# A change to a kernel

A Trainium2 kernel in Tile. Each change is traced through the code before it is run; then its result is given, and at the end why.

## The inputs

From the reference program:

~~~python
D_MODEL = 1024
BATCH = 1
SEQ = 1024
DEPTH = 1
ATTN_HEAD_DIM = 64
ATTN_HEADS = D_MODEL // ATTN_HEAD_DIM
ATTN_KV_HEADS = ATTN_HEADS // 4
ATTN_GROUP = ATTN_HEADS // ATTN_KV_HEADS
WINDOW = 128
MLSTM_HEADS = 8
MLSTM_V_DIM = D_MODEL // MLSTM_HEADS
MLSTM_QK_DIM = MLSTM_V_DIM // 2
MLSTM_CHUNK = 64
CONV_WIDTH = 4
GATE_SOFTCAP = 15.0
D_FF = ((8 * D_MODEL // 3 + 127) // 128) * 128
FFN_RESIDUAL_WEIGHT = 0.5
NORM_EPS = 1e-6
SZ_AQ = ATTN_HEADS * ATTN_HEAD_DIM
SZ_AK = ATTN_KV_HEADS * ATTN_HEAD_DIM
SZ_AV = ATTN_KV_HEADS * ATTN_HEAD_DIM
SZ_MQ = MLSTM_HEADS * MLSTM_QK_DIM
SZ_MK = MLSTM_HEADS * MLSTM_QK_DIM
SZ_MV = MLSTM_HEADS * MLSTM_V_DIM
SZ_MO = MLSTM_HEADS * MLSTM_V_DIM
SZ_MI = MLSTM_HEADS
SZ_MF = MLSTM_HEADS
SZ_GATES = 2 * D_MODEL
F_OFFSET = SPLIT_POINTS[7]
IN_WIDTH = SPLIT_POINTS[8] + SZ_GATES
kernel_name = "hybrid_swa_mlstm_macaron_block"
_drawn_inputs = setup_inputs
def setup_inputs(seed: int = 0) -> dict:
    key = jax.random.key(seed)
    ks = jax.random.split(key, 24)
    f32 = jnp.float32
    def dense(k, fan_in, fan_out):
        return jax.random.normal(k, (DEPTH, fan_in, fan_out), f32) * fan_in ** -0.5
    def gain(k, shape):
        return 1.0 + 0.05 * jax.random.normal(k, shape, f32)
    b_in = 0.02 * jax.random.normal(ks[7], (DEPTH, IN_WIDTH), f32)
    f_bias = jnp.linspace(3.0, 6.0, MLSTM_HEADS, dtype=f32)
    b_in = b_in.at[:, F_OFFSET:F_OFFSET + SZ_MF].add(f_bias)
    return {
        "x": jax.random.normal(ks[0], (BATCH, SEQ, D_MODEL), f32),
        "ffn1_norm": gain(ks[1], (DEPTH, D_MODEL)),
        "ffn1_w_gate": dense(ks[2], D_MODEL, D_FF),
        "ffn1_w_up": dense(ks[3], D_MODEL, D_FF),
        "ffn1_w_down": dense(ks[4], D_FF, D_MODEL),
        "mix_norm": gain(ks[5], (DEPTH, D_MODEL)),
        "w_in": dense(ks[6], D_MODEL, IN_WIDTH),
        "b_in": b_in,
        "attn_sinks": 0.5 * jax.random.normal(ks[8], (DEPTH, ATTN_HEADS), f32),
        "mlstm_conv": jax.random.normal(ks[9], (DEPTH, CONV_WIDTH, SZ_MQ + SZ_MK), f32) * CONV_WIDTH ** -0.5,
        "mlstm_head_norm": gain(ks[10], (DEPTH, MLSTM_HEADS, MLSTM_V_DIM)),
        "w_proj_attn": dense(ks[11], SZ_AQ, D_MODEL),
        "w_proj_mlstm": dense(ks[12], SZ_MV, D_MODEL),
        "w_out": dense(ks[13], D_MODEL, D_MODEL),
        "ffn2_norm": gain(ks[14], (DEPTH, D_MODEL)),
        "ffn2_w_gate": dense(ks[15], D_MODEL, D_FF),
        "ffn2_w_up": dense(ks[16], D_MODEL, D_FF),
        "ffn2_w_down": dense(ks[17], D_FF, D_MODEL),
        "final_norm": gain(ks[18], (D_MODEL,)),
    }
def setup_inputs(seed=0):
    import zlib
    import numpy as np
    out = dict(_drawn_inputs(seed))
    spreads = {}
    factors = {'attn_sinks': 23.659, 'mlstm_head_norm': 4.208, 'ffn2_norm': 3.009}
    for name, (base, spread) in spreads.items():
        noise = np.random.default_rng([zlib.crc32(name.encode()), seed]).standard_normal(out[name].shape)
        drawn = base * np.exp(spread * noise) if base else spread * noise
        out[name] = __import__('jax').numpy.asarray(drawn.astype(out[name].dtype))
    for name, factor in factors.items():
        out[name] = (out[name] * factor).astype(out[name].dtype)
    return out
~~~

## The kernel

This version passes the check below. Parts that the changes do not touch are left out, as marked.

~~~python
from contextlib import ExitStack
import numpy as np
import concourse.bacc as bacc
import concourse.bass as bass
import concourse.tile as tile
from concourse import mybir
from concourse._compat import with_exitstack
from concourse.bass_utils import run_bass_kernel_spmd
F32 = mybir.dt.float32
R32 = mybir.dt.float32r
AF = mybir.ActivationFunctionType
OP = mybir.AluOpType
AX = mybir.AxisListType
PSUM = bass.MemoryType.PSUM
D = 1024
KT = D // 128
S = 1024
HS = S // 2
FT = 2816 // 128
GROUPS = (6, 6, 5, 5)
UNIT = D
EPS = 1e-6
NEG = -1e30
NF = 42
AV_K = (slice(0, 3), slice(3, 6), slice(6, 8))
ATT_US = 1.5
GATE_US = 5.2
LM_US = 2.6
G1_FILL = (range(0, 1), range(1, 3), range(3, 5), range(5, 8))
ATT_FILL = (range(0, 6), range(6, 8))
T_AQ, T_AK, T_MQ, T_MK, T_MO, T_G = 0, 8, 10, 14, 18, 26
class Weights:
    def __init__(self, nc, pool):
        self.nc, self.pool = nc, pool
        self.plan, self.raw, self.parts = [], {}, {}
        self.loaded = self.split = self.whole = self.next = 0
        self.pool_copies = False
    def load_to(self, n):
        while self.loaded < min(n, len(self.plan)):
            key, src = self.plan[self.loaded]
            a, b = src.shape[1:]
            raw = self.pool.tile([128, UNIT], F32, name="wraw", bufs=2)
            v = raw[:, :a * b].rearrange("p (a b) -> p a b", b=b)
            self.nc.sync.dma_start(v, src)
            self.raw[self.loaded] = v
            self.loaded += 1
    def hi_to(self, n):
        n = min(n, len(self.plan))
        self.load_to(n)
        while self.split < n:
            v = self.raw.pop(self.split)
            a, b = v.shape[1:]
            hi = self.pool.tile([128, UNIT], R32, name="whi", bufs=4)
            hv = hi[:, :a * b].rearrange("p (a b) -> p a b", b=b)
            if self.pool_copies:
                self.nc.gpsimd.tensor_copy(hv, v)
            else:
                self.nc.scalar.activation(hv, v, AF.Copy)
            self.parts[self.split] = (hv, v)
            self.split += 1
    def split_to(self, n):
        n = min(n, len(self.plan))
        self.hi_to(n)
        while self.whole < n:
            hv, v = self.parts[self.whole]
            a, b = v.shape[1:]
            lo = self.pool.tile([128, UNIT], R32, name="wlo", bufs=4)
            lv = lo[:, :a * b].rearrange("p (a b) -> p a b", b=b)
            self.nc.vector.tensor_sub(lv, v, hv.bitcast(F32))
            self.parts[self.whole] = (hv, lv)
            self.whole += 1
            self.load_to(self.whole + 2)
    def mid(self):
        self.split_to(self.split)
    def get(self, key, ahead=2):
        i = self.next
        assert self.plan[i][0] == key, (self.plan[i][0], key)
        self.next += 1
        self.split_to(i + ahead)
        self.hi_to(i + 1 + ahead)
        return self.parts.pop(i)
@with_exitstack
def layer(ctx, tc, I, out):
    nc = tc.nc
    ctx.enter_context(tc.manual_schedule())
    consts = ctx.enter_context(tc.tile_pool(name="consts", bufs=1))
    slots = ctx.enter_context(tc.tile_pool(name="slots", bufs=1))
    wpool = ctx.enter_context(tc.tile_pool(name="wpool", bufs=1))
    dram = ctx.enter_context(tc.tile_pool(name="dram", bufs=1, space=bass.MemoryType.DRAM))
    W = Weights(nc, wpool)
    def plan_ffn(n):
        gu, dn = I[f"gu{n}"], I[f"dn{n}"]
        f0 = 0
        for g, G in enumerate(GROUPS):
            for f in range(f0, f0 + G):
                for w in range(2):
                    W.plan.append(((n, "gu", f, w), gu[f, :, w]))
            for r in range(2 if g == len(GROUPS) - 1 else 1):
                for d in range(KT):
                    W.plan.append(((n, "dn", g, d), dn[d, :, f0:f0 + G]))
            f0 += G
    def plan_tile(t):
        W.plan.append((("in", t), I["win"][t]))
    def plan_mv(t):
        for k in range(2):
            W.plan.append((("mv", t, k), I["wmv"][t, k]))
    def plan_mix():
        for k in range(3):
            W.plan.append((("av", k), I["wav"][:, AV_K[k]]))
        for p in range(2):
            plan_tile(T_AK + p)
# ... lines 112 to 116 left out
        for d in range(KT):
            W.plan.append((("pa", d), I["wpa"][d]))
        plan_tile(T_MO), plan_tile(T_MO + 1)
        plan_tile(T_MQ + 1), plan_tile(T_MK + 1), plan_mv(1)
# ... lines 121 to 127 left out
        for w in ("pm", "wo"):
            for d in range(KT):
                W.plan.append(((w, d), I["w" + w][d]))
    plan_ffn(1)
    plan_mix()
    plan_mix()
    plan_ffn(2)
    def const(name, shape, dt=F32):
        return consts.tile(shape, dt, name=name)
    gains = const("gains", [128, 4, KT])
    nc.scalar.dma_start(gains, I["gains"])
    mean = const("mean", [128, 2])
    nc.vector.memset(mean, 1.0 / D)
    mhalf = const("mhalf", [128, 8])
    nc.vector.memset(mhalf, -0.5)
    ident = const("ident", [128, 128])
    iot = slots.tile([128, 16 * HS], F32, name="s2")
    iot, iot2 = iot[:, :256], iot[:, 256:512]
    nc.gpsimd.iota(iot, pattern=[[1, 256]], base=0, channel_multiplier=-1, allow_small_or_imprecise_dtypes=True)
    nc.vector.tensor_scalar(ident, iot[:, :128], 0.0, None, op0=OP.is_equal)
    xd = dram.tile([2, 128, KT, HS], F32, name="xd")
    def late_consts():
        def cc(name, shape, dt=F32):
            return const(name, [128] + shape, dt)
        binf = cc("binf", [NF])
        nc.scalar.dma_start(binf, I["binf"])
        bav = cc("bav", [272])
        nc.scalar.dma_start(bav, bass.AP(tensor=I["bav"].tensor, offset=I["bav"].offset, ap=[[0, 128], [1, 272]]))
        sink = cc("sink", [16])
        nc.scalar.dma_start(sink, bass.AP(tensor=I["sinks"].tensor, offset=I["sinks"].offset, ap=[[0, 128], [1, 16]]))
        conv = cc("conv", [8, 4])
        nc.scalar.dma_start(conv, I["conv"])
        hgain = cc("hgain", [8])
        nc.scalar.dma_start(hgain, I["hgain"])
        bhalf = cc("bhalf", [NF])
        nc.vector.tensor_scalar(bhalf, binf, 0.5, None, op0=OP.mult)
        identr = cc("identr", [128], R32)
        amask = cc("amask", [2, 256])
        lmask = cc("lmask", [128], R32)
        selr = cc("selr", [8], R32)
        self_ = cc("self", [8])
        j0, j1 = iot, iot2
        nc.vector.tensor_copy(identr, ident)
        nc.vector.tensor_scalar(lmask, j0[:, :128], 0.0, NEG, op0=OP.is_lt, op1=OP.mult)
        nc.vector.tensor_scalar(j1, j0, 0.0, None, op0=OP.is_gt)
        nc.vector.scalar_tensor_tensor(j1, j0, 128.0, j1, op0=OP.is_le, op1=OP.mult)
        nc.vector.tensor_scalar(amask[:, 0], j1, -1.0, -NEG, op0=OP.add, op1=OP.mult)
        nc.vector.tensor_copy(amask[:, 1], amask[:, 0])
        nc.vector.memset(amask[:, 1, :128], NEG)
        nc.vector.tensor_copy(self_, ident[:, 0:8])
        for q in range(1, 4):
            nc.vector.tensor_add(self_, self_, ident[:, 32 * q:32 * q + 8])
        nc.vector.tensor_copy(selr, self_)
        psel = cc("psel", [4, 2, 64], R32)
        nc.vector.tensor_copy(psel, self_.rearrange("p (t s) -> p t s", s=2)[:, :, :, None].to_broadcast([128, 4, 2, 64]))
        gmask = cc("gmask", [4])
        gsel = cc("gsel", [8])
        gselT = cc("gselT", [4, 8])
        nc.vector.tensor_reduce(gmask, ident[:, :32].rearrange("p (c h) -> p c h", c=4), axis=AX.X, op=OP.add)
        nc.vector.tensor_add(gsel, ident[:, 0:8], ident[:, 8:16])
        for q in range(2, 4):
            nc.vector.tensor_add(gsel, gsel, ident[:, 8 * q:8 * q + 8])
        nc.vector.tensor_copy(gselT, ident[:, None, 0:8].to_broadcast([128, 4, 8]))
        kh = dram.tile([128, 4, 2, 128], F32, name="kh")
        vh = dram.tile([128, 4, 128], F32, name="vh")
        return binf, bav, sink, conv, hgain, bhalf, identr, amask, lmask, selr, psel, gmask, gsel, gselT, kh, vh
    def nbufs(p):
        return 2 if p in two else 4
    two = []
    bg = []
    def pump():
        for g in list(bg):
            try:
                next(g)
            except StopIteration:
                bg.remove(g)
    def drain():
        while bg:
            pump()
    def stats(pool, acc, x, first):
        sq = pool.tile([128, HS], F32, name="nsq", bufs=nbufs(pool))
        nc.scalar.activation(acc if first else sq, x, AF.Square)
        if not first:
            nc.vector.tensor_add(acc, acc, sq)
    def rstd_of(pool, psum, acc):
        ps = psum.tile([128, 4, 2], F32, name="mm")
        for b in range(4):
            nc.tensor.matmul(ps[:, b], acc[:, 128 * b:128 * b + 128], mean, start=True, stop=True)
        v = pool.tile([128, 4], F32, name="nv", bufs=1)
        nc.vector.tensor_scalar(v, ps[:, :, 0], EPS, None, op0=OP.add)
        nc.gpsimd.tensor_tensor(v, v, mhalf[:, :4], op=OP.pow)
        yield
        ps = psum.tile([128, HS], F32, name="mm")
        for b in range(4):
            nc.tensor.transpose(ps[:, 128 * b:128 * b + 128], v[:, b:b + 1].to_broadcast([128, 128]), ident)
        r = pool.tile([128, HS], F32, name="nr", bufs=1)
        nc.scalar.activation(r, ps, AF.Copy)
        yield r
    def norm(pool, psum, xs, which, H, acc=None):
        if acc is None:
            acc = pool.tile([128, HS], F32, name="nacc", bufs=2)
            for k in range(KT):
                stats(pool, acc, xs(k), k == 0)
                if k % 2:
                    yield
        for r in rstd_of(pool, psum, acc):
            yield
        prev = None
        for k in range(KT + 1):
            if k < KT:
                t = pool.tile([128, HS], F32, name="nsq", bufs=nbufs(pool))
                nc.vector.scalar_tensor_tensor(t, xs(k), gains[:, which, k:k + 1], r, op0=OP.mult, op1=OP.mult)
                nc.scalar.activation(H[:, k, 0], t, AF.Copy)
            if prev is not None:
                eng = nc.gpsimd if k % 2 else nc.vector
                eng.tensor_sub(H[:, k - 1, 1], prev, H[:, k - 1, 0].bitcast(F32))
            prev = t
            yield
    def slot(i, shape, dt=R32):
        return slots.tile([128] + shape, dt, name=f"s{i}")
    def mm3(ps, hi, lo, xh, xl, first, last):
        nc.tensor.matmul(ps, hi, xh, start=first, stop=False)
        nc.tensor.matmul(ps, hi, xl, start=False, stop=False)
        nc.tensor.matmul(ps, lo, xh, start=False, stop=last)
    def ffn(n, pool, psum, X, H, done):
        gs0 = 0
        for g, G in enumerate(GROUPS):
            ga = slot(2 if n == 1 else 1, [4, 2, S])
            gb = pool.tile([128, 2, 2, S], R32, name="gb", bufs=1)
            def gv(i):
                return ga[:, i] if i < 4 else gb[:, i - 4]
            for i in range(G):
                f = gs0 + i
                pp = {}
                wt = [W.get((n, "gu", f, 0))]
                order = [(0, 0), (0, 1), (1, 0), (1, 1)]
                head = g == 0 and i == 0
                if head:
                    wt.append(W.get((n, "gu", f, 1)))
                    order = [(0, 0), (1, 0), (0, 1), (1, 1)]
                    for h in range(2):
                        for w in range(2):
                            pp[w, h] = psum.tile([128, HS], F32, name="mm")
                        for k in range(KT):
                            for w in range(2):
                                hi, lo = wt[w]
                                mm3(pp[w, h], hi[:, k], lo[:, k], H[h][:, k, 0], H[h][:, k, 1], k == 0, k == KT - 1)
                            pump()
                            pump()
                        drain()
                        if h == 0:
                            W.mid()
                for w, h in order:
                    if w == len(wt):
                        wt.append(W.get((n, "gu", f, 1)))
                    hi, lo = wt[w]
                    if not head:
                        ps = psum.tile([128, HS], F32, name="mm")
                        for k in range(KT):
                            mm3(ps, hi[:, k], lo[:, k], H[h][:, k, 0], H[h][:, k, 1], k == 0, k == KT - 1)
                        W.mid()
                        pp[w, h] = ps
                    ps = pp[w, h]
                    if w == 0:
                        t = pool.tile([128, HS], F32, name="nsq", bufs=4)
                        nc.scalar.activation(t, ps, AF.Tanh, scale=0.5)
                        nc.vector.scalar_tensor_tensor(t, t, 1.0, ps, op0=OP.add, op1=OP.mult)
# ... lines 295 to 303 left out
            for halves in (((0,), (1,)) if last else ((0, 1),)):
                for d in range(KT):
                    hi, lo = W.get((n, "dn", g, d))
                    ps = {h: psum.tile([128, HS], F32, name="mm") for h in halves}
                    def go(i, h):
                        x = gv(i)[:, :, h * HS:(h + 1) * HS]
                        mm3(ps[h], hi[:, i], lo[:, i], x[:, 0], x[:, 1], i == 0, i == G - 1)
                    for h in halves:
                        for i in range(G - 1):
                            go(i, h)
                    W.mid()
                    for h in halves:
                        go(G - 1, h)
# ... lines 317 to 321 left out
                    if last:
                        pump()
            gs0 += G
    with ExitStack() as c1:
        pool = c1.enter_context(tc.tile_pool(name="ffn1", bufs=1, reuse_waits="tile"))
        psum = c1.enter_context(tc.tile_pool(name="ps1", bufs=8, space=PSUM, reuse_waits="tile"))
        X = pool.tile([128, KT, S], F32, name="X")
        def xs(h):
            return lambda k: X[:, k, h * HS:(h + 1) * HS]
        for k in range(KT):
            nc.sync.dma_start(X[:, k, :HS], I["x"][0, :, k])
        W.load_to(2)
        for k in range(KT):
            nc.sync.dma_start(X[:, k, HS:], I["x"][1, :, k])
        H = [slot(0, [KT, 2, HS]), slot(1, [KT, 2, HS])]
        first = norm(pool, psum, xs(0), 0, H[0])
        for _ in range(4):
            next(first)
        W.split_to(2)
        for _ in first:
            pass
        bg.append(norm(pool, psum, xs(1), 0, H[1]))
        Hm = []
        def done1(d, h):
            nc.sync.dma_start(xd[h, :, d], X[:, d, h * HS:(h + 1) * HS])
            if h == 0:
                if d == 0:
                    Hm.append(slot(0, [KT, 2, HS]))
                    Hm.append(pool.tile([128, HS], F32, name="nacc", bufs=2))
                stats(pool, Hm[1], X[:, d, :HS], d == 0)
                if d == KT - 1:
                    bg.append(norm(pool, psum, xs(0), 1, Hm[0], acc=Hm[1]))
        (binf, bav, sink, conv, hgain, bhalf, identr, amask, lmask, selr, psel, gmask, gsel, gselT, kh,
         vh) = late_consts()
        ffn(1, pool, psum, X, H, done1)
        drain()
        Hcur = Hm[0]
    c2 = ExitStack()
    pool = c2.enter_context(tc.tile_pool(name="mix", bufs=1, reuse_waits="tile"))
    psum = c2.enter_context(tc.tile_pool(name="psm", bufs=3, space=PSUM, reuse_waits="tile"))
    def mc(name, shape, dt=F32):
        return pool.tile([128] + shape, dt, name=name)
    m0 = pool.tile([128, KT, HS], F32, name="m0", bufs=1)
    hist = mc("hist", [8, 3])
    nc.gpsimd.memset(hist, 0.0)
    C = mc("C", [4, 2, 130])
    nc.gpsimd.memset(C, 0.0)
    GR = mc("GR", [HS], R32)
    nc.gpsimd.memset(GR.bitcast(F32), 0.0)
    mst = mc("mst", [1])
    nc.gpsimd.memset(mst[:8], 0.0)
    cols = mc("cols", [3, 4, 8])
    decc = mc("decc", [4, 4])
    def gemm(key, src, ev):
        hi, lo = W.get(key)
        ps = psum.tile([128, HS], F32, name="mm")
        for k in range(KT):
            mm3(ps, hi[:, k], lo[:, k], src[:, k, 0], src[:, k, 1], k == 0, k == KT - 1)
            if k == 3:
                W.mid()
                yield 2.6
        later = ev(ps)
        yield 2.6
        if later:
            deferred.append(later)
    deferred = []
    def mix(hf, sH, sO, sQ, H, m0):
        queue = []
        state = {"cur": None, "debt": 0.0}
        def step():
            if state["cur"] is None:
                if not queue:
                    return None
                key, g = queue.pop(0)
                state["cur"] = (key, g)
            try:
                t = next(state["cur"][1])
                while t and deferred:
                    deferred.pop(0)()
                pump()
                return t
            except StopIteration:
                done.add(state["cur"][0])
                state["cur"] = None
                return 0.0
        done = set()
        def fill(us):
            state["debt"] += us
            while state["debt"] > 0:
                t = step()
                if t is None:
                    state["debt"] = 0.0
                    return
                state["debt"] -= t
        def ensure(*keys):
            for key in keys:
                while key not in done:
                    assert step() is not None, key
            while deferred:
                deferred.pop(0)()
        def add(key, g):
            queue.append((key, g))
        def ev_k(p):
            def ev(ps):
                b = binf[:, T_AK + p:T_AK + p + 1]
                for s in range(2):
                    r = slice(64 * s, 64 * s + 64)
# ... lines 429 to 436 left out
                if hf == 0:
                    nc.sync.dma_start(kh[:, 2 * p:2 * p + 2], K[:, :, :, HS:].bitcast(F32))
            return ev
        def ev_q(j):
            def ev(ps):
                b = binf[:, j:j + 1]
                for s in range(2):
                    r = slice(64 * s, 64 * s + 64)
                    ro = slice(64 * (1 - s), 64 * (1 - s) + 64)
                    nc.scalar.activation(QS[r, s, j % 4], ps[r], AF.Identity, bias=b[r])
                    nc.vector.scalar_tensor_tensor(QS[ro, s, j % 4], ps[r], b[r], QS[r, s, j % 4].bitcast(F32),
                                                   op0=OP.add, op1=OP.subtract)
            return ev
        def ev_tanh(t, dst):
            def ev(ps):
                nc.scalar.activation(dst, ps, AF.Tanh, bias=bhalf[:, t:t + 1], scale=0.5)
            return ev
        def av_task():
            parts = [W.get(("av", k), ahead=2 if k < 2 else 1) for k in range(3)]
            for b in range(4):
                ps = psum.tile([128, 272], F32, name="mm")
# ... lines 458 to 464 left out
                z = zt[:, b]
                nc.vector.tensor_add(z, ps, bav)
                v = z[:, :256].rearrange("p (u d) -> p u d", d=64)
                o = VS[:, 1 + b]
                nc.scalar.activation(o[:, :, :64], v, AF.Copy)
                nc.vector.tensor_sub(o[:, :, 64:], v, o[:, :, :64].bitcast(F32))
                nc.vector.tensor_copy(zz[:, :, b], z[:, 256:].rearrange("p (g h) -> p g h", g=2))
                W.mid()
                yield 2.8
        def mv_task(t, V):
            bmv = pool.tile([128, 256], F32, name="bmv", bufs=1)
            nc.sync.dma_start(bmv, bass.AP(tensor=I["bmv"].tensor, offset=I["bmv"].offset + 256 * t,
                                           ap=[[0, 128], [1, 256]]))
            parts = [W.get(("mv", t, k)) for k in range(2)]
            nc.gpsimd.memset(V[:, :, :, 128:], 1.0)
            for b in range(4):
                ps = psum.tile([128, 256], F32, name="mm")
# ... lines 482 to 488 left out
                nc.vector.tensor_add(V[:, b, :, :128], ps.rearrange("p (h v) -> p h v", v=128),
                                     bmv.rearrange("p (h v) -> p h v", v=128))
                W.mid()
                yield 2.6
        def ev_conv(kind, t, dst):
            tile_ = (T_MQ if kind == 0 else T_MK) + t
            w = conv[:, 4 * kind + t]
            hs = hist[:, 4 * kind + t]
            def ev(ps):
                z = pool.tile([128, 3 + HS], F32, name="zb", bufs=1)
                nc.gpsimd.tensor_copy(z[:, :3], hs)
                nc.scalar.activation(z[:, 3:], ps, AF.Identity, bias=binf[:, tile_:tile_ + 1])
                nc.vector.tensor_scalar(dst, z[:, 0:HS], w[:, 0:1], None, op0=OP.mult)
                for j in range(1, 4):
                    nc.vector.scalar_tensor_tensor(dst, z[:, j:j + HS], w[:, j:j + 1], dst, op0=OP.mult, op1=OP.add)
                nc.gpsimd.tensor_copy(hs, z[:, HS:])
                def later():
                    th = z[:, :HS]
                    nc.scalar.activation(th, dst, AF.Tanh, scale=0.5)
                    nc.vector.scalar_tensor_tensor(dst, th, 1.0, dst, op0=OP.add, op1=OP.mult)
                return later
            return ev
        def gating(xp):
            def row(i):
                return sc[:32, 128 * i:128 * i + 128]
            def small(i):
                return sc[:, 14 * 128 + 8 * i:14 * 128 + 8 * i + 8]
            pz = xp.tile([128, 2, 128], F32, name="ag", tag="po")
            for i in range(2):
# ... lines 518 to 540 left out
            d1, d2 = small(0)[:32, :4], small(1)[:32, :4]
            nc.vector.tensor_scalar(d1, gmask[:32], cum[:, 127:], None, op0=OP.mult)
            nc.vector.tensor_scalar(d2, gmask[:32], L[:, 127:], None, op0=OP.mult)
            yield
            pr = xp.tile([128, 2, 4], F32, name="ag", tag="po")
            nc.tensor.matmul(pr[:8, 0], gsel[:32], d1, start=True, stop=True)
            nc.tensor.matmul(pr[:8, 1], gsel[:32], d2, start=True, stop=True)
            yield
            rec = small(2)[:8].rearrange("p (i c) -> p i c", i=2)
# ... lines 550 to 559 left out
            pb = xp.tile([128, 4], F32, name="ag", tag="po")
            nc.tensor.matmul(pb[:32], gselT[:8].rearrange("p c h -> p (c h)"), mp[:, :4], start=True, stop=True)
            yield
            mc_, nme = small(6)[:32, 0:1], small(6)[:32, 1:2]
            nc.vector.scalar_tensor_tensor(d1, pb[:32], 1.0, gmask[:32], op0=OP.mult, op1=OP.mult, accum_out=mc_)
            nc.vector.tensor_scalar(M, L, mc_, None, op0=OP.max)
            nc.vector.tensor_scalar(nM, M, -1.0, None, op0=OP.mult)
# ... lines 567 to 571 left out
            pc = xp.tile([128, 3, 4, 8], F32, name="ag", tag="po")
            for i, r in enumerate((a, em, wk)):
                nc.tensor.transpose(pc[:, i].rearrange("p c h -> p (c h)"), r, ident[:32, :32])
            pd = xp.tile([128, 4, 4], F32, name="ag", tag="pt")
            for t in range(4):
                nc.tensor.matmul(pd[:, t], psel[:8, t].rearrange("p s d -> p (s d)").bitcast(F32), dec,
                                 start=True, stop=True)
            yield
            nc.vector.tensor_copy(cols, pc)
            nc.vector.tensor_copy(decc, pd)
            for i, r in enumerate((nM, wi)):
                pg = xp.tile([128, HS], F32, name="ag", tag=("po", "pt")[i])
                for c in range(4):
                    nc.tensor.matmul(pg[:8, 128 * c:128 * c + 128], ident[:32, 8 * c:8 * c + 8], r, start=True, stop=True)
                yield
                b = 64 * i
# ... lines 588 to 591 left out
        def attn_rounds(xp, ap, blocks, gate, Ob):
            st = {}
            def scores(i):
                u, n = blocks[i]
                p, s = divmod(u, 2)
                ps = xp.tile([128, 4, 256], F32, name="sc", tag="sc")
                for j in range(4):
                    q = QS[:, s, j, 128 * n:128 * n + 128]
                    nc.tensor.matmul(ps[:, j], q, K[:, s, 0, 128 * n:128 * n + 256], start=j % 2 == 0, stop=False,
                                     skip_group_check=True)
                    nc.tensor.matmul(ps[:, j], q, K[:, s, 1, 128 * n:128 * n + 256], start=False, stop=j % 2 == 1,
                                     skip_group_check=True)
                st[i] = ps
            def soft(i):
                u, n = blocks[i]
                ps = st[i]
                P = ap.tile([128, 4, 256], F32, name="P", bufs=3)
                mk = amask[:, 1 if (hf == 0 and n == 0) else 0]
                m = ap.tile([128, 4, 4], F32, name="am", bufs=3)
                sk = sink[:, 4 * u:4 * u + 4]
# ... lines 612 to 618 left out
            def expo(i):
                P, m = st[i]
                for j in range(4):
                    nc.scalar.activation(P[:, j], P[:, j], AF.Exp, bias=m[:, 0, j:j + 1], accum_out=m[:, 2, j:j + 1])
                nc.scalar.activation(m[:, 1], m[:, 1], AF.Exp)
            def scale(i):
                P, m = st[i]
                nc.vector.tensor_add(m[:, 2], m[:, 2], m[:, 1])
                nc.vector.reciprocal(m[:, 3], m[:, 2])
                nc.gpsimd.tensor_tensor(P[:, :2], P[:, :2], m[:, 3, :2][:, :, None].to_broadcast([128, 2, 256]),
                                        op=OP.mult)
                for j in range(2, 4):
                    nc.vector.tensor_scalar(P[:, j], P[:, j], m[:, 3, j:j + 1], None, op0=OP.mult)
            def flip(i):
                P, m = st[i]
                pt = xp.tile([128, 2, 4, 128], F32, name="pt", tag="pt")
                for b in range(2):
                    for j in range(4):
                        nc.tensor.transpose(pt[:, b, j], P[:, j, 128 * b:128 * b + 128], ident)
                T = (PTh, ap.tile([128, 2, 4, 128], R32, name="PT", bufs=1))
                st[i] = (pt, T)
            def flip_hi(i):
                pt, T = st[i]
                for b in range(2):
                    nc.scalar.activation(T[0][:, b], pt[:, b], AF.Copy)
            def flip_lo(i):
                pt, T = st[i]
                for b in range(2):
                    nc.vector.tensor_sub(T[1][:, b], pt[:, b], T[0][:, b].bitcast(F32))
                st[i] = T
            def pv(i):
                u, n = blocks[i]
                T = st[i]
                po = xp.tile([128, 4, 128], F32, name="po", tag="po")
                for b in range(2):
                    for x in range(2):
                        nc.tensor.matmul(po, VS[:, n + b, u], T[x][:, b], start=b == 0 and x == 0, stop=b == 1 and x == 1)
                t = ap.tile([128, 4, 128], F32, name="ot", bufs=1)
                st[i] = (po, t)
            def out_a(i):
                po, t = st[i]
                nc.scalar.activation(t[:64], po[64:], AF.Copy)
            def out_b(i):
                po, t = st[i]
                r = slice(64 * (blocks[i][0] % 2), 64 * (blocks[i][0] % 2) + 64)
                nc.vector.tensor_add(t[r], po[:64], t[:64])
            def out_c(i):
                u, n = blocks[i]
                p, s = divmod(u, 2)
                po, t = st.pop(i)
                r = slice(64 * s, 64 * s + 64)
                if not Ob:
                    Ob.append(slot(sO, [KT, 2, HS]))
                o = Ob[0][r, 4 * p:4 * p + 4, :, 128 * n:128 * n + 128]
                nc.gpsimd.tensor_copy(o[:, :, 0], t[r])
                nc.gpsimd.tensor_sub(o[:, :, 1], t[r], o[:, :, 0].bitcast(F32))
            N = len(blocks)
            for i in range(N + 4):
                def at(k, *fs):
                    if 0 <= i - k < N and blocks[i - k] is not None:
                        for f in fs:
                            f(i - k)
# ... lines 681 to 704 left out
        def lm_weights(xp, lp, t):
            q, k, V = lm[t]
            def bank(shape):
                return xp.tile([128] + shape, F32, name="lm", tag="lm")
            Wt = lp.tile([128, 2, 4, 128], F32, name="Wt", bufs=2)
            qw = lp.tile([128, HS], F32, name="qw", bufs=2)
            kw = lp.tile([128, 4, 2, 64], F32, name="kw", bufs=2)
# ... lines 712 to 732 left out
            for h in range(2):
                r = slice(64 * h, 64 * h + 64)
                ps = bank([4, 128])
                for c in range(4):
                    nc.tensor.matmul(ps[:, c], k[r, 128 * c:128 * c + 128], q[r, 128 * c:128 * c + 128],
                                     start=c == 0, stop=c == 3, skip_group_check=True)
                yield
                nc.vector.scalar_tensor_tensor(Wt[:, h], ps, 1.0 / 32.0, Wt[:, h], op0=OP.mult, op1=OP.mult)
        def lm_state(xp, lp, t):
            q, k, V = lm[t]
            Wt, qw, kw = wts[t]
            def bank(shape):
                return xp.tile([128] + shape, F32, name="lm", tag="lm")
            ensure(("mv", t))
            y = lp.tile([128, 4, 2, 130], F32, name="y", bufs=1)
            den = lp.tile([128, 4, 4, 2], F32, name="den", bufs=1)
            sq = lp.tile([128, HS], F32, name="hr", bufs=1)[:, :128]
            for c in range(4):
                first = hf == 0 and c == 0
                last = hf == 1 and c == 3
                tk = slice(128 * c, 128 * c + 128)
                if not last:
                    pu = bank([2, 130])
                    nc.tensor.matmul(pu, kw[:, c], V[:, c], start=True, stop=True)
                pn = bank([2, 130])
                if not first:
                    nc.tensor.matmul(pn, qw[:, tk], C[:, t], start=True, stop=False, skip_group_check=True)
                for h in range(2):
                    nc.tensor.matmul(pn[:, h], Wt[:, h, c], V[:, c, h], start=first and h == 0, stop=h == 1,
                                     skip_group_check=True)
                yield
                for h in range(0 if last else 2):
                    r = slice(64 * h, 64 * h + 64)
                    if first:
                        nc.vector.tensor_copy(C[r, t, h], pu[r, h])
                    else:
# ... lines 769 to 771 left out
                for h in range(2):
                    nc.scalar.activation(sq, pn[:, h, :128], AF.Square, accum_out=den[:, 1, c, h:h + 1])
                yield
            if t < 2:
# ... lines 776 to 783 left out
            f = den[:, 3].rearrange("p c h -> p (c h)")
            nc.gpsimd.tensor_tensor(f, den[:, 1].rearrange("p c h -> p (c h)"), mhalf, op=OP.pow)
            yield
            nc.vector.tensor_mul(den[:, 3], den[:, 3], den[:, 2])
# ... lines 788 to 791 left out
            for h in range(2):
# ... lines 793 to 798 left out
                r = lp.tile([128, HS], F32, name="hr", bufs=1)
                nc.vector.scalar_tensor_tensor(r, mg[0][:, hd], 1.0, py.rearrange("p c t -> p (c t)"),
                                               op0=OP.add, op1=OP.mult)
                g = hgain[:, hd:hd + 1]
                nc.scalar.activation(HM[:, hd, 0], r, AF.Copy, scale=g)
                nc.vector.scalar_tensor_tensor(HM[:, hd, 1], r, g, HM[:, hd, 0].bitcast(F32),
                                               op0=OP.mult, op1=OP.subtract)
        def pair_inputs(p):
            if hf:
                nc.gpsimd.dma_start(K[:, :, :, :128], kh[:, 2 * p:2 * p + 2])
            elif p == 0:
                nc.gpsimd.memset(K[:, :, :, :128].bitcast(F32), 0.0)
            add(("ak", p), gemm(("in", T_AK + p), H, ev_k(p)))
            for j in range(4 * p, 4 * p + 4):
                add(("aq", j), gemm(("in", T_AQ + j), H, ev_q(j)))
            for j in ATT_FILL[p]:
                add(("g0", j), gemm(("in", T_G + j), H, ev_tanh(T_G + j, m0[:, j])))
        lm = {}
        def add_qkv(t, p):
            q = p.tile([128, HS], F32, name="lq", bufs=1)
            k = p.tile([128, HS], F32, name="lk", bufs=1)
            V = p.tile([128, 4, 2, 130], F32, name="lv", bufs=1)
            add(("mq", t), gemm(("in", T_MQ + t), H, ev_conv(0, t, q)))
            add(("mk", t), gemm(("in", T_MK + t), H, ev_conv(1, t, k)))
            add(("mv", t), mv_task(t, V))
            lm[t] = (q, k, V)
        with ExitStack() as ca:
            xp = ca.enter_context(tc.tile_pool(name=f"psa{hf}", bufs=1, space=PSUM, reuse_waits="tile"))
            ap = ca.enter_context(tc.tile_pool(name=f"att{hf}", bufs=1, reuse_waits="tile"))
            VS = ap.tile([128, 5, 4, 128], R32, name="VS", bufs=1)
# ... lines 829 to 831 left out
            if hf:
                nc.gpsimd.dma_start(VS[:, 0], vh)
            else:
                nc.gpsimd.memset(VS[:, 0].bitcast(F32), 0.0)
            add("av", av_task())
            sq_ = slot(sQ, [16 * HS])
            QS = sq_[:, :8 * HS].rearrange("p (s j t) -> p s j t", s=2, j=4)
            PTh = sq_[:, 8 * HS + 4 * 640:8 * HS + 4 * 640 + 1024].rearrange("p (b j q) -> p b j q", b=2, j=4)
            K = sq_[:, 8 * HS:8 * HS + 4 * 640].rearrange("p (s i t) -> p s i t", s=2, i=2)
            pair_inputs(0)
            ensure("av")
            if hf == 0:
                nc.sync.dma_start(vh, VS[:, 4].bitcast(F32))
            gate = gating(xp)
            for _ in range(5):
                next(gate)
                fill(GATE_US)
            ensure(("aq", 3))
# ... lines 850 to 854 left out
            O = Ob[0]
        ensure(*[("g0", j) for j in range(8)])
        def ev_pa(d):
            def ev(ps):
                nc.vector.scalar_tensor_tensor(m0[:, d], m0[:, d], 1.0, ps, op0=OP.add, op1=OP.mult)
            return ev
        for d in range(KT):
            add(("pa", d), gemm(("pa", d), O, ev_pa(d)))
        HM = slot(sQ, [KT, 2, HS])
        with ExitStack() as cl:
            xp = cl.enter_context(tc.tile_pool(name=f"psl{hf}", bufs=5, space=PSUM, reuse_waits="tile"))
            lp = cl.enter_context(tc.tile_pool(name=f"lst{hf}", bufs=1, reuse_waits="tile"))
            mg = []
            def alloc_mg():
                mg.append(slot(sO, [16, HS], F32))
                yield 0.0
            add("mg", alloc_mg())
            wts = {}
            def run(*gens):
                gens = list(gens)
                while gens:
                    for g in list(gens):
                        try:
                            next(g)
                        except StopIteration:
                            gens.remove(g)
                    fill(LM_US)
            def add_mo(t):
                for hd in (2 * t, 2 * t + 1):
                    add(("mo", hd), gemm(("in", T_MO + hd), H,
                                         lambda ps, hd=hd: ev_tanh(T_MO + hd, mg[0][:, hd])(ps)))
# ... lines 886 to 888 left out
            for t in range(4):
# ... lines 890 to 895 left out
                if t < 3:
                    gens.append(lm_weights(xp, lp, t + 1))
                run(*gens)
            ensure(*[("g1", j) for j in range(8)])
        MG = slot(sH, [KT, 2, HS])
        def ev_pm(d):
            def ev(ps):
                t = mg[0][:, 8 + d]
                nc.vector.scalar_tensor_tensor(t, t, 1.0, ps, op0=OP.add, op1=OP.mult)
                nc.vector.scalar_tensor_tensor(t, t, 0.5, m0[:, d], op0=OP.mult, op1=OP.add)
                nc.scalar.activation(MG[:, d, 0], t, AF.Copy)
                nc.vector.tensor_sub(MG[:, d, 1], t, MG[:, d, 0].bitcast(F32))
            return ev
        for d in range(KT):
            add(("pm", d), gemm(("pm", d), HM, ev_pm(d)))
        ensure(("pm", KT - 1))
        return MG
    MG = mix(0, 0, 1, 2, Hcur, m0)
    with ExitStack() as c3:
        op = c3.enter_context(tc.tile_pool(name="res", bufs=1, reuse_waits="tile"))
        two.append(op)
        xb = pool.tile([128, KT, HS], F32, name="m0", bufs=1)
        for k in range(KT):
            nc.sync.dma_start(xb[:, k], xd[1, :, k])
        Hcur = slot(1, [KT, 2, HS])
        bg.append(norm(op, psum, lambda k: xb[:, k], 1, Hcur))
        xr = {}
        def xload(d):
            if d < KT:
                xr[d] = op.tile([128, HS], F32, name="xr", bufs=2)
                nc.sync.dma_start(xr[d], xd[0, :, d])
        def ev_res(d):
            def ev(ps):
                nc.vector.scalar_tensor_tensor(xr[d], ps, 0.5, xr[d], op0=OP.mult, op1=OP.add)
                nc.sync.dma_start(xd[0, :, d], xr[d])
            return ev
        xload(0)
        for d in range(KT):
# ... lines 934 to 937 left out
    m0 = pool.tile([128, KT, HS], F32, name="m0", bufs=1)
    MG = mix(1, 1, 0, 2, Hcur, m0)
    c2.close()
    pool = ctx.enter_context(tc.tile_pool(name="ffn2", bufs=1, reuse_waits="tile"))
    psum = ctx.enter_context(tc.tile_pool(name="ps2", bufs=8, space=PSUM, reuse_waits="tile"))
    X = pool.tile([128, KT, S], F32, name="X")
# ... lines 944 to 946 left out
    def xs2(h):
        return lambda k: X[:, k, h * HS:(h + 1) * HS]
    H = [slot(0, [KT, 2, HS]), slot(2, [KT, 2, HS])]
    bg.append(norm(pool, psum, xs2(0), 2, H[0]))
    for d in range(KT):
        hi, lo = W.get(("wo", d))
        ps = psum.tile([128, HS], F32, name="mm")
        for k in range(KT):
            mm3(ps, hi[:, k], lo[:, k], MG[:, k, 0], MG[:, k, 1], k == 0, k == KT - 1)
            if k % 4 == 3:
                W.mid()
                pump()
        x = X[:, d, HS:]
        nc.vector.scalar_tensor_tensor(x, ps, 0.5, x, op0=OP.mult, op1=OP.add)
        if d == 0:
            acc = pool.tile([128, HS], F32, name="nacc2", bufs=1)
        stats(pool, acc, x, d == 0)
    drain()
    bg.append(norm(pool, psum, xs2(1), 2, H[1], acc=acc))
    fa = {}
    def final(h):
        for r in rstd_of(pool, psum, fa[h]):
            yield
        for k in range(KT):
            x = X[:, k, h * HS:(h + 1) * HS]
            nc.vector.scalar_tensor_tensor(x, x, gains[:, 3, k:k + 1], r, op0=OP.mult, op1=OP.mult)
            nc.sync.dma_start(out[h, :, k], x)
            yield
    def done2(d, h):
        if d == 0:
            fa[h] = pool.tile([128, HS], F32, name="nacc", bufs=2)
        stats(pool, fa[h], X[:, d, h * HS:(h + 1) * HS], d == 0)
        if d == KT - 1:
            bg.append(final(h))
    ffn(2, pool, psum, X, H, done2)
    drain()
def _lay_out(i):
    c = np.ascontiguousarray
    r = {}
    r["x"] = c(i["x"][0].T.reshape(KT, 128, 2, HS).transpose(2, 1, 0, 3))
    for n in (1, 2):
        g = i[f"ffn{n}_w_gate"][0].reshape(KT, 128, FT, 128)
        u = i[f"ffn{n}_w_up"][0].reshape(KT, 128, FT, 128)
        r[f"gu{n}"] = c(np.stack([g, u], 0).transpose(3, 2, 0, 1, 4))
        r[f"dn{n}"] = c(i[f"ffn{n}_w_down"][0].reshape(FT, 128, KT, 128).transpose(2, 1, 0, 3))
    def per_part(v):
        return c(v.reshape(-1, 128).T)
    r["gains"] = c(np.stack([per_part(v) for v in (i["ffn1_norm"][0], i["mix_norm"][0], i["ffn2_norm"][0],
                                                   i["final_norm"])], 1))
    w, b = i["w_in"][0], i["b_in"][0]
    at = np.cumsum([0, 1024, 256, 256, 512, 512, 1024, 1024, 8, 8, 2048])
# ... lines 998 to 1001 left out
    r["win"] = c(w[:, fcols].reshape(KT, 128, NF, 128).transpose(2, 1, 0, 3))
    r["binf"] = per_part(b[fcols])
    tcols = np.concatenate([np.arange(part[n].start, part[n].stop) for n in ("av", "mi", "mf")])
    r["wav"] = c(w[:, tcols].reshape(KT, 128, 272).transpose(1, 0, 2))
    r["bav"] = c(b[tcols])
    r["wmv"] = c(w[:, part["mv"]].reshape(2, 4, 128, 4, 256).transpose(3, 0, 2, 1, 4))
    r["bmv"] = c(b[part["mv"]])
    r["sinks"] = c(i["attn_sinks"][0])
    r["conv"] = c(i["mlstm_conv"][0].reshape(4, 8, 128).transpose(2, 1, 0))
    r["hgain"] = c(i["mlstm_head_norm"][0].T)
    for n, m in (("wpa", i["w_proj_attn"][0][perm]), ("wpm", i["w_proj_mlstm"][0]), ("wwo", i["w_out"][0])):
        r[n] = c(m.reshape(KT, 128, KT, 128).transpose(2, 1, 0, 3))
    return r
def kernel(**inputs):
    arrays = _lay_out({n: np.asarray(v) for n, v in inputs.items()})
    nc = bacc.Bacc("TRN2", target_bir_lowering=False, num_devices=1)
    I = {n: nc.dram_tensor(n, a.shape, mybir.dt.from_np(a.dtype), kind="ExternalInput").ap() for n, a in arrays.items()}
    out = nc.dram_tensor("out_0_dram", (2, 128, KT, HS), F32, kind="ExternalOutput").ap()
    with tile.TileContext(nc) as tc:
        layer(tc, I, out)
    r = run_bass_kernel_spmd(nc, [arrays], core_ids=[0])
    y = np.asarray(r.results[0]["out_0_dram"])
    return np.ascontiguousarray(y.transpose(2, 1, 0, 3).reshape(D, S).T.reshape(1, S, D))
~~~

## The check

Each version is built for the chip and then run in the instruction-level simulator with its race detector on. The run must end, and the outputs must be finite and agree with the reference within bounds. A version can fail by a data race, a semaphore race, a deadlock, NaN or inf, wrong values, a read of memory that it has not written, or a refusal by the build. The simulator fills memory that was never written with NaN and refuses most reads of bytes that still belong to an earlier tile. Tile gives a tile its slot at its first write; tiles of one tag take their slots in the order in which the code first writes them, while other ready work may be reordered; a deadlock over slots is found when the kernel is built.

## Change 1, to the kernel above

~~~diff
--- before.py
+++ after.py
@@ -146,6 +146,7 @@
     nc.gpsimd.iota(iot, pattern=[[1, 256]], base=0, channel_multiplier=-1, allow_small_or_imprecise_dtypes=True)
     nc.vector.tensor_scalar(ident, iot[:, :128], 0.0, None, op0=OP.is_equal)
     xd = dram.tile([2, 128, KT, HS], F32, name="xd")
+    late = {}
     def late_consts():
         def cc(name, shape, dt=F32):
             return const(name, [128] + shape, dt)
@@ -190,7 +191,7 @@
         nc.vector.tensor_copy(gselT, ident[:, None, 0:8].to_broadcast([128, 4, 8]))
         kh = dram.tile([128, 4, 2, 128], F32, name="kh")
         vh = dram.tile([128, 4, 128], F32, name="vh")
-        return binf, bav, sink, conv, hgain, bhalf, identr, amask, lmask, selr, psel, gmask, gsel, gselT, kh, vh
+        late.update(locals())
     def nbufs(p):
         return 2 if p in two else 4
     two = []
@@ -204,11 +205,11 @@
     def drain():
         while bg:
             pump()
-    def stats(pool, acc, x, first):
+    def stats(pool, acc, x, first, eng=nc.vector):
         sq = pool.tile([128, HS], F32, name="nsq", bufs=nbufs(pool))
         nc.scalar.activation(acc if first else sq, x, AF.Square)
         if not first:
-            nc.vector.tensor_add(acc, acc, sq)
+            eng.tensor_add(acc, acc, sq)
     def rstd_of(pool, psum, acc):
         ps = psum.tile([128, 4, 2], F32, name="mm")
         for b in range(4):
@@ -217,19 +218,20 @@
         nc.vector.tensor_scalar(v, ps[:, :, 0], EPS, None, op0=OP.add)
         nc.gpsimd.tensor_tensor(v, v, mhalf[:, :4], op=OP.pow)
         yield
+        yield
         ps = psum.tile([128, HS], F32, name="mm")
         for b in range(4):
             nc.tensor.transpose(ps[:, 128 * b:128 * b + 128], v[:, b:b + 1].to_broadcast([128, 128]), ident)
         r = pool.tile([128, HS], F32, name="nr", bufs=1)
         nc.scalar.activation(r, ps, AF.Copy)
         yield r
-    def norm(pool, psum, xs, which, H, acc=None):
+    def norm(pool, psum, xs, which, H, acc=None, eng=nc.vector):
         if acc is None:
-            acc = pool.tile([128, HS], F32, name="nacc", bufs=2)
+            acc = pool.tile([128, HS], F32, name="nacc", bufs=nbufs(pool) // 2)
             for k in range(KT):
-                stats(pool, acc, xs(k), k == 0)
-                if k % 2:
-                    yield
+                stats(pool, acc, xs(k), k == 0, eng)
+                yield
+        yield
         for r in rstd_of(pool, psum, acc):
             yield
         prev = None
@@ -275,8 +277,9 @@
                             pump()
                             pump()
                         drain()
-                        if h == 0:
-                            W.mid()
+                        W.mid()
+                if f == 2 and n == 1:
+                    late_consts()
                 for w, h in order:
                     if w == len(wt):
                         wt.append(W.get((n, "gu", f, 1)))
@@ -334,28 +337,34 @@
         for k in range(KT):
             nc.sync.dma_start(X[:, k, HS:], I["x"][1, :, k])
         H = [slot(0, [KT, 2, HS]), slot(1, [KT, 2, HS])]
-        first = norm(pool, psum, xs(0), 0, H[0])
-        for _ in range(4):
+        first, other = norm(pool, psum, xs(0), 0, H[0]), norm(pool, psum, xs(1), 0, H[1], eng=nc.gpsimd)
+        for _ in range(KT + 2):
             next(first)
         W.split_to(2)
+        next(first)
+        next(first)
+        for _ in range(KT):
+            next(other)
+            next(first)
         for _ in first:
             pass
-        bg.append(norm(pool, psum, xs(1), 0, H[1]))
+        bg.append(other)
         Hm = []
         def done1(d, h):
             nc.sync.dma_start(xd[h, :, d], X[:, d, h * HS:(h + 1) * HS])
             if h == 0:
                 if d == 0:
                     Hm.append(slot(0, [KT, 2, HS]))
-                    Hm.append(pool.tile([128, HS], F32, name="nacc", bufs=2))
+                    Hm.append(pool.tile([128, HS], F32, name="nacc", bufs=nbufs(pool) // 2))
                 stats(pool, Hm[1], X[:, d, :HS], d == 0)
                 if d == KT - 1:
                     bg.append(norm(pool, psum, xs(0), 1, Hm[0], acc=Hm[1]))
-        (binf, bav, sink, conv, hgain, bhalf, identr, amask, lmask, selr, psel, gmask, gsel, gselT, kh,
-         vh) = late_consts()
         ffn(1, pool, psum, X, H, done1)
         drain()
         Hcur = Hm[0]
+    (binf, bav, sink, conv, hgain, bhalf, identr, amask, lmask, selr, psel, gmask, gsel, gselT, kh, vh) = (
+        late[n] for n in ("binf", "bav", "sink", "conv", "hgain", "bhalf", "identr", "amask", "lmask", "selr", "psel",
+                          "gmask", "gsel", "gselT", "kh", "vh"))
     c2 = ExitStack()
     pool = c2.enter_context(tc.tile_pool(name="mix", bufs=1, reuse_waits="tile"))
     psum = c2.enter_context(tc.tile_pool(name="psm", bufs=3, space=PSUM, reuse_waits="tile"))
@@ -974,7 +983,7 @@
             yield
     def done2(d, h):
         if d == 0:
-            fa[h] = pool.tile([128, HS], F32, name="nacc", bufs=2)
+            fa[h] = pool.tile([128, HS], F32, name="nacc", bufs=nbufs(pool) // 2)
         stats(pool, fa[h], X[:, d, h * HS:(h + 1) * HS], d == 0)
         if d == KT - 1:
             bg.append(final(h))
~~~

### Trace

1. The hunks, in order.
 - (a) A dict `late = {}` is added in `layer`.
 - (b) `late_consts` ends with `late.update(locals())` in place of the return.
 - (c) `stats` takes `eng`, which runs the add of `acc` and `sq` (tags nacc, nsq).
 - (d) `rstd_of` has one more bare `yield`. `norm` takes `eng`, has nacc bufs `nbufs(pool) // 2`, yields per k, and yields once more before `rstd_of`.
 - (e) In the ffn head, `W.mid()` runs for both h. `late_consts()` is called at `f == 2 and n == 1`.
 - (f) The prologue interleaves two norms, `first` and `other` (H[0] in s0, H[1] in s1, tags nacc, nsq, nr, mm).
 - (g) `Hm` uses the new nacc count. The call of `late_consts` before `ffn(1, ...)` goes, and the names are unpacked from `late` after c1.
 - (h) `done2` uses the new nacc count.

2. Hunks (a), (b) and the unpacking in (g): are all names present? `late_consts` assigns binf, bav, sink, conv, hgain, bhalf, identr, amask, lmask, selr, psel, gmask, gsel, gselT, kh and vh as locals. `locals()` holds them under those names. FFN1 runs f = 0..21, so f == 2 is met once, with n == 1, and the dict is filled before the unpacking after c1. The names close. `mix` is only called later, so its closure finds them.

3. Hunk (c): is the Pool add legal? `eng.tensor_add(acc, acc, sq)` with `nc.gpsimd` takes three F32 SBUF tiles of [128, 512]. The Trainium skill's GPSIMD page bars PSUM, and no operand here is in PSUM. `sq` comes from ScalarE's Square, an ordinary dependency that Tile's semaphores carry. It is legal.

4. Hunk (d): generator counts for `first`. Stats yield 8 times (k = 0..7), the new yield is the 9th, and the first yield of `rstd_of` (after the pow) is the 10th. `for _ in range(KT + 2)` takes exactly 10. Two more `next(first)` take the added yield and then `yield r`, so the transposes and the Copy into `r` are issued. The variable `r` in `for r in rstd_of(...)` is bound to None at the bare yields and to the tile at the last, so the scaling sees the tile.

5. Hunk (f): interleaving. Eight trips each issue one stat of `other` and one scaling step of `first`.
 - Trip 0: `other` takes the second nacc and writes it directly by Square. It also calls `pool.tile` for nsq, but that tile is not written at k = 0. `first` then writes t0.
 - Trip 1: `other` writes sq, used by the Pool add. `first` writes t1 and subtracts with t0.
 - Trip 7 ends with t7 as `prev`. The drain loop runs k = 8 and finishes.
 - The nsq tag has 4 buffers. `first` keeps at most two t alive and `other` one sq, so 4 suffice. There are two nacc buffers for the two sums.
 - The reuse of nr (bufs 1) by `other` comes after all scaling of `first` is issued. There is no cycle.

6. `bg.append(other)`: is H[1] ready before h = 1 of the head? `other` has taken 8 yields. What remains is 1 + 3 yields and 9 scaling steps. The head pumps twice per k, 16 in all for h = 0, then `drain()`. H[1] is fully written before the h = 1 matmuls are issued. The mm tag has 8 banks: pp holds 2 at h = 0 and `other` adds 2, so that closes too.

7. Hunk (e), first part: the extra `W.mid()`. After `get((1,"gu",0,0))`, `split_to(2)` and `hi_to(3)` have run. After the second get, `split_to(3)` and `hi_to(4)` have run. `mid` at h = 0 gives `split_to(4)`, with whole = 4 and 4 wlo buffers. At h = 1 split is 4 and whole is 4, so only `load_to(4)` is asked for and nothing is issued. It has no effect there.

8. Hunk (e), second part: what does `late_consts` read at its new place? It reads `ident`, a consts tile, and `j0, j1 = iot, iot2`. These are slices of `iot = slots.tile([128, 16 * HS], F32, name="s2")`. The pool is `slots`, bufs=1, so tag s2 has one slot. The reads include `nc.vector.tensor_scalar(lmask, j0[:, :128], ...)` and `nc.vector.tensor_scalar(j1, j0, ...)`, and `j1` is also written in that tile. So the iota tile must live until those instructions are done.

9. Who else takes tag s2 before f == 2? In `ffn`, `ga = slot(2 if n == 1 else 1, [4, 2, S])`, with `slot` building `name=f"s{i}"`. For n = 1 this is s2 in the same pool. The size is 4*2*1024*4 = 32768 bytes per partition, the same as 16*512*4. One slot cannot hold both.

10. When is `ga` first written? `gv(i)` is `ga[:, i]` for i < 4. For g = 0, f = i. The lines that fill gv (295 to 303) are left out. The printed lines show that each (w, h) makes `t` from the gate's `ps`, and the nsq tag has only 4 buffers. The down loop reads `gv(i)[:, :, ...]` for every i. The natural place for the product is the w = 1 turn of each f, so f = 0 writes gv(0) and f = 1 writes gv(1), both in `ga`, before the f = 2 trip. This placement is an inference from the printed parts.

11. Does the order then close? Trip by trip:
 - Before ffn: iota writes the iot tile and `ident` reads it.
 - f = 0: the first write of `ga` needs the s2 slot, so it needs the iot tile's release.
 - That release depends on all of iot's accessors, and these now include the VectorE reads and writes of `j0` and `j1` in `late_consts`.
 - f = 2: those accessors are issued, after the f = 0 and f = 1 work on the same engines.

 `ctx.enter_context(tc.manual_schedule())` keeps the written order, as its name says. The write of `ga` waits for instructions that stand behind it in VectorE's queue. The Trainium skill gives VectorE a strict FIFO queue, so the later reads cannot overtake it. That is a cycle over one slot.

12. Could the reads be hoisted? `late_consts` depends on nothing in ga, so a scheduler free to move ready work past the blocked write could escape. The hand-kept order makes that doubtful but leaves some chance. In the old place, before `ffn(1, ...)`, every access to iot preceded the first write of `ga`, so the old order had no cycle.

13. Remaining places: are the moved constants used before f == 2? They are used by `mix` and what follows only, while `gains`, `mean`, `mhalf` and `ident` stay early. Hunk (h): ffn2 is not in `two`, so nacc is still 2. For the res pool, nbufs is 2, so nacc is 1. Its norm with acc None uses one sum, so that is safe.

14. Weighing: the names, engines, generator counts and buffer counts close. The one fault is the iota tile in tag s2, still accessed at f == 2 after `ga` claims the same single slot at f = 0. It would be met first, at build, as a wait that cannot be satisfied. The forecast is a deadlock over slots. The residual doubt is a scheduler that hoists the late constants.

Verdict before the run: it deadlocks (chance of passing: 13 in 100).

### Result

The version deadlocked.

~~~text
DeadlockException: Deadlock detected!
Tile s2_215 (needed by I-380, InstActivation from kernel.py::303) is waiting for a slot of tag 's2' (without tag= or offset=, a tile's tag is its name) of pool 'slots' (bufs=1); all of that tag's slots are held by s2_75.
Tile wraw_417 (needed by I-418, InstDMACopy from kernel.py::44) is waiting for a slot of tag 'wraw' (without tag= or offset=, a tile's tag is its name) of pool 'wpool' (bufs=2); all of that tag's slots are held by wraw_221, wraw_324.
If the tiles on a line above must be live at the same time, raise bufs= for their tag or give some of them another tag.
  line 1029, in kernel: with tile.TileContext(nc) as tc:
~~~

## Trying a fix

Steps 8 to 11 found this: `s2_75` is the iota tile and `s2_215` is `ga`. The blocked write, I-380, is a ScalarE activation, not a VectorE product. The `wraw` line follows, since the splits freeing `wraw_221` and `wraw_324` queue behind it.

~~~diff
--- before.py
+++ after.py
@@ -148,5 +148,5 @@
     xd = dram.tile([2, 128, KT, HS], F32, name="xd")
     late = {}
-    def late_consts():
+    def late_consts(pool):
         def cc(name, shape, dt=F32):
             return const(name, [128] + shape, dt)
@@ -168,5 +168,7 @@
         selr = cc("selr", [8], R32)
         self_ = cc("self", [8])
-        j0, j1 = iot, iot2
+        jt = pool.tile([128, HS], F32, name="nsq", bufs=4)
+        j0, j1 = jt[:, :256], jt[:, 256:]
+        nc.gpsimd.iota(j0, pattern=[[1, 256]], base=0, channel_multiplier=-1, allow_small_or_imprecise_dtypes=True)
         nc.vector.tensor_copy(identr, ident)
         nc.vector.tensor_scalar(lmask, j0[:, :128], 0.0, NEG, op0=OP.is_lt, op1=OP.mult)
@@ -280,5 +282,5 @@
                         W.mid()
                 if f == 2 and n == 1:
-                    late_consts()
+                    late_consts(pool)
                 for w, h in order:
                     if w == len(wt):
~~~

The first iota tile is now last read for `ident`, before `ga` is written. The late constants keep their place at f = 2 and take a fresh iota in one `nsq` tile, whose 512 columns hold both halves of 256, so no space is added. All its accesses are issued inside `late_consts`. The risk is a left-out line that keeps `nsq` tiles alive across trips, or a second fault hidden by the build's stop; both look small. Chance of passing: 88 in 100.

The patched version passed the check.

The run confirms that the build finds an order and the values agree; the patched version was not run on a chip. The patch cures the fault for the check and keeps `late_consts` at f == 2. It gives up one more Pool iota and a brief hold on one `nsq` buffer, and leaves `iot2` unused. A tile of its own in `consts` would cost more space and was not tried. The other hunks were not tested alone.

## Why change 1 failed

A tile can take the single slot of its tag only after every access to the tile that holds it, and those accesses include any that the code writes later. The deadlock here comes from that rule, with `bufs=1` on pool `slots`, and from the order kept under `manual_schedule`. Before the change, `late_consts()` stood ahead of `ffn(1, ...)`, so every access to the iota tile was written before the products of f = 0 could claim the slot.

On a chip. The build stops while the instructions are being ordered, so no program exists and nothing reaches a chip.

The trace in hindsight. Steps 8 to 10 and the wait over one slot in step 11 decided it, and the patched version supports them: with the late accesses taken off tag `s2`, the build finds an order.

Step 11 is false where it puts the first write of `ga` in VectorE's queue: the message names an `InstActivation`, which is ScalarE work, so VectorE's FIFO does not by itself hold the late accesses behind that write. With each engine's work kept in written order, the printed lines close the cycle over two queues: the `Tanh` of f = 1 stands behind the blocked activation on ScalarE, and the VectorE `scalar_tensor_tensor` that reads its `t` stands ahead of the late accesses. That path is inferred, since the message does not list it. Step 10 is loose where it says that each (w, h) makes `t`: the code does so only under `if w == 0:`.

Step 10 placed the first write of `ga` on left-out lines, and step 11 read the meaning of `manual_schedule` from its name; the result supports both, with an activation as the first writer. Step 12's doubt, that the late reads might be hoisted, is settled: they were not. The trace named no second fault, and the patched version showed none. It did not foresee the `wraw` wait.

To carry over. When a block is moved later under a manual schedule, list every tile it still touches and count the tiles of the same tag that are first written between the old place and the new one. If one of them needs the slot of a tile that the block still touches, check that none of the block's accesses waits, through queue order or data, for that first write.
